# A change to a kernel

A Trainium2 kernel in raw Bass. Each change is traced through the code before it is run; then its result is given, and at the end why.

## The inputs

From the reference program:

~~~python
D_MODEL = 1024
BATCH = 1
SEQ = 256
DEPTH = 4
DEC_BATCH = 8
DEC_SEQ = 1
PAST_LEN = 1024
PAGE_SIZE = 128
N_MIXERS = 3
PLE_DIM = 256
D_FF = 4 * D_MODEL
NORM_EPS = 1e-6
CONV_W = 4
SSD_EXPAND = 2
SSD_D_INNER = SSD_EXPAND * D_MODEL
SSD_HEAD_DIM = 64
SSD_HEADS = SSD_D_INNER // SSD_HEAD_DIM
SSD_GROUPS = 8
SSD_STATE = 128
SSD_CONV_DIM = SSD_D_INNER + 2 * SSD_GROUPS * SSD_STATE
SSD_IN_DIM = SSD_D_INNER + SSD_CONV_DIM + SSD_HEADS
SSD_CHUNK = 128
MOBA_HEADS = 8
MOBA_HEAD_DIM = D_MODEL // MOBA_HEADS
MOBA_BLOCK = 256
MOBA_TOPK = 3
MOBA_QBLOCK = 8
LRU_WIDTH = D_MODEL
LRU_BLOCKS = 8
LRU_BLOCK_W = LRU_WIDTH // LRU_BLOCKS
LRU_C = 8.0
N_SSD_LAYERS = (DEPTH + 2) // 3
N_MOBA_LAYERS = (DEPTH + 1) // 3
N_LRU_LAYERS = DEPTH // 3
N_PAGES = PAST_LEN // PAGE_SIZE
N_POOL_PAGES = (DEC_BATCH * N_PAGES * 5) // 4
kernel_name = 'ssd_moba_rglru_hybrid_step'
~~~

The reference program's inputs, by name, type and shape:

~~~text
x_prompt: float32 [1, 256, 1024]
x_sample: float32 [8, 1, 1024]
state_ssd_conv: float32 [2, 8, 3, 4096]
state_ssd: float32 [2, 8, 32, 64, 128]
cache_k: float32 [1, 80, 128, 8, 128]
cache_v: float32 [1, 80, 128, 8, 128]
page_table: int32 [8, 8]
state_lru_conv: float32 [1, 8, 3, 1024]
state_lru: float32 [1, 8, 1024]
p_prompt: float32 [4, 1, 256, 256]
p_sample: float32 [4, 8, 1, 256]
norm_mix: float32 [4, 1024]
norm_mlp: float32 [4, 1024]
norm_ple: float32 [4, 1024]
norm_final: float32 [1024]
ssd_w_in: float32 [2, 1024, 6176]
ssd_conv_w: float32 [2, 4, 4096]
ssd_conv_b: float32 [2, 4096]
ssd_dt_bias: float32 [2, 32]
ssd_a_log: float32 [2, 32]
ssd_d: float32 [2, 32]
ssd_norm: float32 [2, 2048]
ssd_w_out: float32 [2, 2048, 1024]
moba_w_qkv: float32 [1, 1024, 3072]
moba_w_o: float32 [1, 1024, 1024]
lru_w_in: float32 [1, 1024, 2048]
lru_conv_w: float32 [1, 4, 1024]
lru_conv_b: float32 [1, 1024]
lru_w_a: float32 [1, 8, 128, 128]
lru_b_a: float32 [1, 8, 128]
lru_w_x: float32 [1, 8, 128, 128]
lru_b_x: float32 [1, 8, 128]
lru_lambda: float32 [1, 1024]
lru_w_out: float32 [1, 1024, 1024]
mlp_w_up: float32 [4, 1024, 4096]
mlp_w_down: float32 [4, 4096, 1024]
ple_w_proj: float32 [4, 256, 1024]
ple_w_gate: float32 [4, 1024, 1024]
~~~

## The kernel

This version passes the check below. Parts that the changes do not touch are left out, as marked.

~~~python
from contextlib import ExitStack
import concourse.bass as bass
from concourse import mybir
F32 = mybir.dt.float32
F32R = mybir.dt.float32r
I32 = mybir.dt.int32
BF16 = mybir.dt.bfloat16
ALU = mybir.AluOpType
ACT = mybir.ActivationFunctionType
AX = mybir.AxisListType.X
ds = bass.ds
P = 128
D = 1024
KT = D // P
SEQ = 256
# ... lines 16 to 28 left out
MH = 8
# ... lines 30 to 39 left out
def plan():
    stages, g, col = [], 0, 0
    for i in range(DEPTH):
        if i in SSD_LAYERS:
            mix = [("xbc", 16, 1), ("z", 8, 1), ("ssd_out", 8, 2)]
        elif i == 1:
            mix = [("qkv", 12, 1), ("wo", 4, 1)]
# ... lines 47 to 53 left out
def build_trunk(nc, t_in, t_out):
    stages, total = plan()
    stage = {(s["layer"], s["name"]): s for s in stages}
    ctx = ExitStack()
    with ctx:
# ... lines 59 to 150 left out
        M, m1 = row(0, [("qkv", [P, 3 * MH, T]), ("att", [P, KT, T]), ("rowS", [NB, 3, D])])
        pg, m2 = row(m1, [(f"pg{j}", [P, MH, P]) for j in range(PAGES)])
# ... lines 153 to 155 left out
        ms, m4 = row(x1, [("sR", [32, 1056]),
                          ("qk", [P, NB, MH]), ("gsum", [32, BLOCKS]), ("geq", [32, BLOCKS]), ("gmax", [32, BLOCKS]), ("gbias", [32, BLOCKS]),
                          ("gexp", [32, BLOCKS + 1]), ("gown", [32, 2]), ("gsc", [32, 8]), ("bco", [P, 64]),
                          ("sq0", [P, PAGES, MH]), ("sq1", [P, PAGES, MH])])
        ms["sS"] = at("sS", [P, PAGES, 64], m3)
        for name, shape, off in (("dg", [32, 32], 0), ("ov", [P, 64], 256), ("headsel", [P, 4, MH], 512)):
            ms[name] = at(name, shape, x0 + 4 * MH * P * (PGX + 2) + off)
        pgx = [at(f"pgx{k}", [P, MH, P], x0 + 4 * MH * P * k) for k in range(PGX)]
        pm = at("pm", [P, PAGES, NB, 4 * MH], x0 + 4 * MH * P * PGX)
        vO = [at("vO0", [P, MH, P], x1), at("vO1", [P, MH, P], x0)]
        pgw = [nc.alloc_sbuf_tensor_at(f"pgw{k}", [P, MH, P], F32, offset=w0 + 4 * MH * P * k) for k in range(8)]
        pgr = [raw[2 + k // 2][:].rearrange("p k n -> p (k n)")[:, (k % 2) * MH * P:(k % 2 + 1) * MH * P].rearrange("p (h d) -> p h d", h=MH)
               for k in range(4)]
        early = [t[:] for t in pgw] + pgr + [t[:] for t in pgx]
# ... lines 170 to 235 left out
        s_att, s_pr, s_pm = sem("s_att"), sem("s_pr"), sem("s_pm")
        s_pv = [sem(f"s_pv{c}") for c in range(4)]
        s_vd, s_vo, s_vt = sem("s_vd"), sem("s_vo"), sem("s_vt")
# ... lines 239 to 242 left out
        s_lgl, s_lgt, s_loT, s_loE = sem("s_lgl"), sem("s_lgt"), sem("s_loT"), sem("s_loE")
        block = ctx.enter_context(nc.Block())
        def weights(st):
            i, name = st["layer"], st["name"]
            q = i // 3
            return {
                "xbc": lambda: t_in["ssd_w_in"][q][:, 2048:2048 + CONVD],
                "z": lambda: t_in["ssd_w_in"][q][:, 0:2048],
                "ssd_out": lambda: t_in["ssd_w_out"][q],
                "qkv": lambda: t_in["moba_w_qkv"][0],
                "wo": lambda: t_in["moba_w_o"][0],
                "lru_in": lambda: t_in["lru_w_in"][0],
                "lru_out": lambda: t_in["lru_w_out"][0],
                "up": lambda: t_in["mlp_w_up"][i],
                "down": lambda: t_in["mlp_w_down"][i],
                "gate": lambda: t_in["ple_w_gate"][i],
            }[name]()
        def sweep(eng, st, body, first=0, last=None, peel=False):
            unroll = 8 if st["kq"] == 4 else 4
            n = st["n"] // unroll if last is None else last
            if st["name"] == "qkv" and eng is not nc.sync or st["name"] == "xbc" and eng in (nc.scalar, nc.vector):
                for it in range(first, n):
                    body(it)
                return
            if (peel or st["g0"] == 0) and first == 0:
                body(0)
                first = 1
            if n - first == 1:
                body(first)
            elif n > first:
                with eng.Fori(first, n) as it:
                    body(it)
        def unroll_of(st):
            return 8 if st["kq"] == 4 else 4
        def skewed(eng, n, front, back, mid=lambda g, b: None):
            front(0, 0)
            mid(0, 0)
            front(1, 1)
            back(0, 0)
            mid(1, 1)
            with eng.Fori(1, n // 2) as it:
                front(it * 2, 0)
                back(it * 2 - 1, 1)
                mid(it * 2, 0)
                front(it * 2 + 1, 1)
                back(it * 2, 0)
                mid(it * 2 + 1, 1)
            back(n - 1, 1)
# ... lines 291 to 297 stand in the diff
            return range(max(0, 2 * r - 13), 2 * r - 11) if r >= 6 else range(0)
        def mix_count(i):
            return sum(GROUPS if k in SSD_LAYERS else 4 if k == 2 else 1 for k in range(i + 1))
        def sum_adds(m):
            return 3 * m
        def split_input(n):
            return (pin["pH"], pin["pL"]) if n % 3 == 2 else (xH, xL)
        def is_first(it):
            return isinstance(it, int) and it == 0
        last_bank = (3 + stage[DEPTH - 1, "gate"]["c0"]) % 2
        def gain_col(n):
            return 96 if n == 3 * DEPTH else 32 * (n % 3) + KT * (n // 3)
        @block.sync
        def _(sp):
            def loads(st, first=0, last=None):
                w = weights(st)
                def body(it):
                    for u in range(unroll_of(st)):
                        r = it * unroll_of(st) + u
                        g = r + st["g0"]
                        if not (isinstance(g, int) and g < 4):
                            sp.wait_ge(s_lo, g - 3)
                        if st["kq"] == 1:
                            cols, kq = r * CHUNK, 0
                        else:
                            cols, kq = (it * (unroll_of(st) // st["kq"]) + u // st["kq"]) * CHUNK, u % st["kq"]
                        src = w[kq * D:(kq + 1) * D, ds(cols, CHUNK)]
                        sp.dma_start(raw[u % 4][:], src.rearrange("(k p) n -> p k n", p=P)).then_inc(s_raw[u % 4], 16)
                sweep(sp, st, body, first, last)
            def load_one(st, r):
                sp.wait_ge(s_lo, st["g0"] + r - 3)
                col, kq = r // st["kq"] * CHUNK, r % st["kq"]
                src = weights(st)[kq * D:(kq + 1) * D, col:col + CHUNK]
                sp.dma_start(raw[r % 4][:], src.rearrange("(k p) n -> p k n", p=P)).then_inc(s_raw[r % 4], 16)
            outs = [0]
            def store(dst, src):
                outs[0] += 1
                sp.dma_start(dst, src).then_inc(s_out, 16)
            def stored():
                sp.wait_ge(s_out, 16 * outs[0])
            sp.wait_ge(s_load, 16 * 6)
            for i in range(DEPTH):
                q = i // 3
                if i in SSD_LAYERS:
                    loads(stage[i, "xbc"])
                    loads(stage[i, "z"])
                    out = stage[i, "ssd_out"]
                    load_one(out, 0)
# ... lines 346 to 376 left out
                elif i == 1:
                    loads(stage[i, "qkv"])
# ... lines 379 to 385 left out
                    for hh in range(MH):
# ... lines 387 to 390 left out
                    sp.wait_ge(s_vd, 60)
# ... lines 392 to 408 left out
                if i == 1:
                    for b in range(2):
                        sp.wait_ge(s_kst[b], 32 * MH // 2)
# ... lines 412 to 420 left out
        def _(pe):
# ... lines 422 to 647 left out
            def moba():
                qkv, S_ = M["qkv"], slice(SEQ, T)
                def rows(j, dst):
                    for hh in range(MH):
                        t_ = tr(dst[0:NB, hh // 4, (hh % 4) * P:(hh % 4 + 1) * P], qkv[:, 8 * j + hh, S_], P)
# ... lines 653 to 660 left out
                def after_qkv(it, u):
                    r = it * 4 + u
                    if r == 4:
                        pe.wait_ge(s_ev, stage[1, "qkv"]["c0"] + 4)
# ... lines 665 to 670 left out
                project(stage[1, "qkv"], xH, xL, norm=3, after=after_qkv)
                pe.wait_ge(s_ev, stage[1, "qkv"]["c0"] + 12)
# ... lines 673 to 694 left out
                def front(hh):
                    if hh == 0:
                        pe.wait_ge(s_pr, 5)
                    else:
                        pe.wait_ge(s_msc, hh)
                    for j in range(4):
                        tr(kv_bank[:, j * P:(j + 1) * P], qkv[:, 8 + 8 * (j // 2) + hh, (j % 2) * P:(j % 2 + 1) * P], P)
                    mm(score_bank[:, 0:P], qkv[:, hh, 0:P], qkv[:, 8 + hh, 0:P], start=True, stop=True)
                    mm(score_bank[:, P:3 * P], qkv[:, hh, P:SEQ], qkv[:, 8 + hh, 0:SEQ], start=True, stop=True).then_inc(s_mtp, 1)
                def weights_T(hh):
                    pe.wait_ge(s_mP, hh + 1)
                    if hh:
                        pe.wait_ge(s_mpt, hh)
                    for j in range(3):
                        t_ = tr(pt_bank[:, j * P:(j + 1) * P], mh[f"sc{hh % 2}"][:, j * P:(j + 1) * P], P)
                    t_.then_inc(s_mpT, 1)
                def head_sum(hh):
                    b = hh % 2
                    pe.wait_ge(s_mpt, hh + 1)
                    if hh:
                        pe.wait_ge(s_moe, hh)
                    mm(out_bank[:, 0:SEQ], mh[f"kvt{b}"][:, 2, :], mh[f"pt{b}"][:, 0:SEQ], start=True, stop=False)
                    mm(out_bank[:, P:SEQ], mh[f"kvt{b}"][:, 3, :], mh[f"pt{b}"][:, SEQ:3 * P],
                       start=False, stop=True).then_inc(s_mo, 1)
                def quad(i):
                    n, half = i // 8, i // 2
                    if i % 2 == 0:
                        pe.wait_ge(s_pr, half + 1 if n == 0 else 10)
                    for c in range(4):
                        t = 4 * i + c
                        buf, landed, count = value_slot(t)
                        pe.wait_ge(landed, count)
                        for e in range(2):
                            t_ = mm(A[n][32 * c:32 * c + 32, e, :], pm[:, t % PAGES, half, :],
                                    buf[:, 4 * e:4 * e + 4, :].rearrange("p h d -> p (h d)"),
                                    start=(i % 8 == 0), stop=(i % 8 == 7), skip_group_check=True)
                        t_.then_inc(s_vd, 1)
                def gather(n):
                    pe.wait_ge(s_vo, n + 1)
                    for hh in range(MH):
                        t_ = mm(A[0][:, n, 4 * hh:4 * hh + 4], vO[n][:, hh, :], ms["headsel"][:, :, hh], start=True, stop=True)
                    t_.then_inc(s_vt, 1)
                scores_T(0)
                query(4)
                shares_T(0)
                quad(0)
                front(0)
                quad(1)
                quad(2)
                quad(3)
                weights_T(0)
                query(5)
                head_sum(0)
                front(1)
                weights_T(1)
                quad(4)
                head_sum(1)
                query(6)
                front(2)
                quad(5)
                weights_T(2)
                front(3)
                head_sum(2)
                query(7)
                quad(6)
                weights_T(3)
                head_sum(3)
                front(4)
                quad(7)
                weights_T(4)
                scores_T(1)
# ... lines 766 to 786 stand in the diff
                pe.wait_ge(s_mixl, mix_count(1))
                project(stage[1, "wo"], ao["oH"], ao["oL"])
            def lru():
                def states(it, u):
                    if not (is_first(it) and u == 3):
                        return
                    pe.wait_ge(s_lld, 16 * 4)
                    for k in range(KT):
                        tr(bank[2][:, k * 24:(k + 1) * 24], L["lcst"][:, k * P:(k + 1) * P], 24)
                    for k in range(KT):
                        t_ = tr(bank[2][:, 192 + k * 8:200 + k * 8], L["lst"][:, k * P:(k + 1) * P], 8)
                    t_.then_inc(s_lT, 1)
                def gates(n):
                    pe.wait_ge(s_lc, n + 1)
                    if n == 0:
                        pe.wait_ge(s_lTe, 1)
                    if n >= 2:
                        pe.wait_ge(s_lth, n - 1)
                    mm(A[n % 2][:, 0, 0:T], L["wax"][:, n, :], L["xc"][:, n, :], start=True, stop=True)
                    mm(A[n % 2][:, 1, 0:T], L["wax"][:, 8 + n, :], L["xc"][:, n, :], start=True, stop=True).then_inc(s_lg, 1)
                def after_in(it, u):
                    states(it, u)
                    if not is_first(it) and u > 1:
                        gates(2 * u - 4)
                        gates(2 * u - 3)
                project(stage[2, "lru_in"], xH, xL, norm=6, after=after_in)
                for n in range(4, KT):
                    gates(n)
                def rows(it, u):
                    if u:
                        return
                    pe.wait_ge(s_lth, KT)
                    for k in range(KT):
                        tr(A[0][0:LAST, k // 4, (k % 4) * P:(k % 4 + 1) * P], L["XR"][:, k, 256:256 + LAST], P)
                    for k in range(KT):
                        t_ = tr(A[1][0:9, k // 4, (k % 4) * P:(k % 4 + 1) * P], L["hs"][:, k, 255:T], P)
                    t_.then_inc(s_loT, 1)
                project(stage[2, "lru_out"], lo_["oH"], lo2["oL"], after=rows, pairs=mix_count(1))
            def mlp_ple(i):
                project(stage[i, "up"], xH, xL, norm=3 * i + 1)
                pe.wait_ge(s_ple, 48 * (i + 1))
                pe.wait_ge(s_std, 3 * i + 2)
                for k in range(2):
                    for c in range(2):
                        tr(A[0][:, k, c * P:(c + 1) * P], ml["prow"][:, c, k * P:(k + 1) * P], P)
                    t_ = tr(A[0][:, k, SEQ:T], ml["prow8"][:, k * P:(k + 1) * P], NB)
                t_.then_inc(s_pT, 1)
                def acts(u):
# ... lines 835 to 855 left out
            for i in range(DEPTH):
                if i in SSD_LAYERS:
                    ssd(i, i // 3)
                elif i == 1:
# ... lines 860 to 891 left out
        def _(act):
            fn = nc.scalar.activation
            def split(st, it, u):
                U = unroll_of(st)
                g = it * U + (u + st["g0"])
                if isinstance(g, int) and g + 2 >= total:
                    return
                turn = it * (U // 4) + (st["g0"] // 4 + (u + 2) // 4)
                act.wait_ge(s_raw[(u + 2) % 4], turn * 16 + 16)
                act.wait_ge(s_mm, g + 1)
                fn(whi[u % 2][:], raw[(u + 2) % 4][:], ACT.Copy).then_inc(s_hi, 1)
# ... lines 903 to 905 left out
            def splits(st, evac=None, norm=None, extra=None, held=0):
                def body(it):
                    for u in range(unroll_of(st)):
                        if not (held and it * unroll_of(st) + u >= st["n"] - held):
                            split(st, it, u)
# ... lines 911 to 922 left out
            def splits_out(st, n, after=None):
                def body(it):
                    U, kq_n = unroll_of(st), st["kq"]
                    for u in range(U):
# ... lines 927 to 929 left out
                        split(st, it, u)
# ... lines 931 to 976 left out
            def ssd(i, q):
# ... lines 978 to 997 left out
                split(stage[i, "z"], 0, 0)
# ... lines 999 to 1016 left out
                for r in range(8):
                    if 0 < r < 7:
                        split(z, r // 4, r % 4)
# ... lines 1020 to 1050 left out
                for g in range(GROUPS):
# ... lines 1052 to 1055 left out
                    if g == 1:
                        split(z, 1, 3)
# ... lines 1058 to 1088 left out
            def moba():
                def query_rows(j, src):
                    act.wait_ge(s_rowT, j + 1)
                    fn(M["rowS"][:, j, :], src[0:NB].rearrange("b a n -> b (a n)"), ACT.Copy).then_inc(s_row, 1)
                def key_sums(t):
                    n, j = t // PAGES, t % PAGES
                    act.wait_ge(s_km, t + 1)
                    for hh in range(4):
                        f = fn(pg[f"pg{j}"][:, hh, :], pg[f"pg{j}"][:, hh, :], ACT.Copy, accum_out=ms[f"sq{n % 2}"][:, j, hh:hh + 1])
                    f.then_inc(s_ka, 1)
                def beside_qkv(r, u):
                    if r == 4:
                        query_rows(0, A[0])
                    for t in keys_after(r):
                        key_sums(t)
                splits(stage[1, "qkv"], beside_qkv, norm=3, held=2)
                query_rows(1, G[0])
                query_rows(2, G[1])
                def exponentials(f):
                    act.wait_ge(s_sR, f + 1)
                    o = (G[0], A[1])[f]
                    for b in range(BLOCKS):
                        fn(ms["sR"][:, b * 256:(b + 1) * 256], o[0:32, b // 2, (b % 2) * 256:(b % 2 + 1) * 256], ACT.Exp, scale=SCALE,
                           bias=ms["gbias"][:, b:b + 1], accum_out=ms["gexp"][:, b:b + 1])
                    fn(ms["gexp"][:, BLOCKS:BLOCKS + 1], ms["gown"][:, f:f + 1], ACT.Exp, scale=SCALE, bias=ms["gsc"][:, 2:3]).then_inc(s_sE, 1)
                def weigh(hh):
                    act.wait_ge(s_msc, hh + 1)
                    b = hh % 2
                    sc, nm, rs = mh[f"sc{b}"], mh[f"nm{b}"], mh[f"rs{b}"]
                    fn(sc[:, 0:P], sc[:, 0:P], ACT.Exp, scale=SCALE, bias=nm[:, 0:1], accum_out=rs[:, 0:1])
                    fn(sc[:, P:3 * P], sc[:, P:3 * P], ACT.Exp, scale=SCALE, bias=nm[:, 1:2], accum_out=rs[:, 1:2]).then_inc(s_mex, 1)
                def turned(hh):
                    act.wait_ge(s_mpT, hh + 1)
                    if hh >= 2:
                        act.wait_ge(s_mo, hh - 1)
                    fn(mh[f"pt{hh % 2}"][:], pt_bank[:, 0:3 * P], ACT.Copy).then_inc(s_mpt, 1)
                def summed(n):
                    act.wait_ge(s_vd, 4 * PAGES * (n + 1))
                    fn(vO[n][:].rearrange("p h d -> p (h d)"), A[n][:].rearrange("p a n -> p (a n)"), ACT.Copy).then_inc(s_vo, 1)
                for t in range(keys_after(11)[-1] + 1, NB * PAGES):
                    key_sums(t)
                    if t == 31:
                        exponentials(0)
                    for hh in range(4):
                        if t == (37, 42, 50, 57)[hh]:
                            weigh(hh)
                        if t == (39, 44, 52, 59)[hh]:
                            turned(hh)
                    if t == 61:
                        weigh(4)
# ... lines 1139 to 1153 stand in the diff
                act.wait_ge(s_att, 2)
                fn(ao["oH"][:, :, SEQ:T], M["att"][:, :, SEQ:T], ACT.Copy).then_inc(s_mixh, 1)
                splits_out(stage[1, "wo"], 4)
            def lru():
                st = stage[2, "lru_in"]
                XR, xc, thr, la = L["XR"], L["xc"], L["thr"], L["la"]
                def gate_tanh(k):
                    act.wait_ge(s_lg, k + 1)
                    fn(thr[:, k, :], A[k % 2][:, 0, 0:T], ACT.Tanh, scale=0.5, bias=lsp["bah"][:, k:k + 1])
                    fn(L["thi"][:, k, :], A[k % 2][:, 1, 0:T], ACT.Tanh, scale=0.5, bias=lsp["bxh"][:, k:k + 1]).then_inc(s_lth, 1)
                for u in range(4):
                    split(st, 0, u)
                    if u == 0:
                        root(6)
                    if u:
                        act.wait_ge(s_lgl, u)
                        fn(L["a2"][:, 2 * u - 2:2 * u, :], L["a2"][:, 2 * u - 2:2 * u, :], ACT.Tanh, scale=GELU_A).then_inc(s_lgt, 1)
                halves = (slice(0, 4), slice(4, 8))
                def decay_parts(n):
                    s4 = halves[n]
                    act.wait_ge(s_lla, n + 1)
                    fn(thr[:, s4], la[:, s4], ACT.Tanh, scale=-1.0)
                    fn(L["a2"][:, s4], la[:, s4], ACT.Exp, scale=2.0).then_inc(s_la, 1)
                    fn(la[:, s4], la[:, s4], ACT.Exp).then_inc(s_lb, 1)
                for u in range(4):
                    if u < 3:
                        split(st, 1, u)
                    if u == 0:
                        act.wait_ge(s_lgl, 4)
                        fn(L["a2"][:, 6:8, :], L["a2"][:, 6:8, :], ACT.Tanh, scale=GELU_A).then_inc(s_lgt, 1)
                    act.wait_ge(s_ev, st["c0"] + 4 + u + 1)
                    for k in (2 * u, 2 * u + 1):
                        fn(xc[:, k, 0:SEQ], XR[:, k, 0:SEQ], ACT.Identity, bias=colB[:, 32 + k:33 + k], scale=colB[:, k:k + 1]).then_inc(s_lt0, 1)
                    if u > 1:
                        gate_tanh(2 * u - 4)
                        gate_tanh(2 * u - 3)
                gate_tanh(4)
                gate_tanh(5)
                decay_parts(0)
                gate_tanh(6)
                gate_tanh(7)
                decay_parts(1)
                for n, s4 in enumerate(halves):
                    act.wait_ge(s_lv, n + 1)
                    fn(thr[:, s4], thr[:, s4], ACT.Sqrt).then_inc(s_lsq, 1)
                for n, s4 in enumerate(halves):
                    act.wait_ge(s_ly, n + 1)
                    fn(lo_["oH"][:, s4], xc[:, s4], ACT.Copy).then_inc(s_mixh, 1)
                split(st, 1, 3)
# ... lines 1203 to 1209 left out
            def mlp_ple(i):
# ... lines 1211 to 1220 left out
                def up_body(it):
                    for u in range(4):
                        split(stage[i, "up"], it, u)
# ... lines 1224 to 1234 left out
                for u in range(4):
                    if u == 0:
                        split(stage[i, "gate"], 0, u)
# ... lines 1238 to 1240 left out
                    if u:
                        split(stage[i, "gate"], 0, u)
                    high(3 * i + 3, u)
                    square_of(i + 1, u)
            for i in range(DEPTH):
                if i in SSD_LAYERS:
                    ssd(i, i // 3)
                elif i == 1:
# ... lines 1249 to 1260 left out
        def _(pool):
# ... lines 1262 to 1330 left out
                for k in range(3):
                    gp.tensor_tensor(cp[:, k], taps[:, :, :, k], colC[:, q, k * CT:(k + 1) * CT].unsqueeze(2).to_broadcast([P, CT, NB]), ALU.mult)
                pool.drain()
                gp.tensor_tensor(cp[:, 0], cp[:, 0], cp[:, 1], ALU.add)
                gp.tensor_tensor(cp[:, 2], cp[:, 2], colE[:, q * CT:(q + 1) * CT].unsqueeze(2).to_broadcast([P, CT, NB]), ALU.add)
                pool.drain()
                gp.tensor_tensor(S["spre"][:], cp[:, 0], cp[:, 2], ALU.add).then_inc(s_cp, 1)
                pool.wait_ge(s_dt7, q + 1)
                def scaled(g):
                    n, b = GROUPS * q + g, g % 2
                    pool.wait_ge(s_xd, n + 1)
                    if g >= 2:
                        pool.wait_ge(s_st, n - 1)
                    for c in range(2):
                        f = gp.tensor_tensor(grp[f"xde{b}"][:, c], grp[f"xd{b}"][:, c],
                                             hv2["tm"][:, 4 + c, 4 * g:4 * g + 4].unsqueeze(2).to_broadcast([P, 4, 64]), ALU.mult)
                    f.then_inc(s_xde, 1)
                def build(j):
                    if j < 2:
                        src, m, o = (hv2["rtH"], hv2["rtL"])[j], mask8[:], (smp["xmH"], smp["xmL"])[j][:]
                        side = 0
                    else:
                        half = slice(8 * (j % 2), 8 * (j % 2) + 8)
                        src, m, o = (hv2["rtH"], hv2["rtL"])[j // 2 - 1], mask16[:, half], (bdH, bdL)[j // 2 - 1][:, half, :]
                        side = 1
                    gp.tensor_tensor(o, src[:, side, :].bitcast(F32).unsqueeze(1).to_broadcast([P, 8, P]),
                                     m.unsqueeze(2).to_broadcast([P, 8, P]), ALU.mult).then_inc(s_bd, 1)
                for g in range(GROUPS):
                    scaled(g)
                    if 1 <= g < 7:
                        build(g - 1)
                pool.wait_ge(s_yev, GROUPS * (q + 1))
                for g in range(GROUPS):
                    zz = Z["zs"][:, 2 * g:2 * g + 2, 0:SEQ]
                    gp.tensor_tensor(Z["xbc"][:, 2 * g:2 * g + 2, 0:SEQ], zz, zz, ALU.mult).then_inc(s_gq, 1)
            def moba():
                pool.wait_ge(s_ev, stage[1, "qkv"]["c0"])
                pool.dma_start(ptab[:], t_in["page_table"].rearrange("b j -> (b j)").unsqueeze(0)).then_inc(s_tab, 16)
                pool.wait_ge(s_tab, 16)
                def page(pool_dram, t, buf, landed):
                    pid = pool.value_load(ptab[0:1, ds(t, 1)], min_val=0, max_val=pool_dram.shape[1] - 1)
                    pool.dma_start(buf, pool_dram[0][ds(pid, 1)].rearrange("o t h d -> t (o h) d")).then_inc(landed, 16)
                def key_page(n, j):
                    if not (isinstance(n, int) and n == 0):
                        pool.wait_ge(s_kd, n * PAGES + (j - 7))
                        pool.wait_ge(s_ka, n * PAGES + (j - 7))
                    page(t_in["cache_k"], n * PAGES + j, pg[f"pg{j}"][:], s_pg[j])
                def value_page(t):
# ... lines 1379 to 1384 stand in the diff
                    page(t_in["cache_v"], t, buf, landed)
                for j in range(PAGES):
                    key_page(0, j)
                with gp.Fori(1, 3) as it:
                    for j in range(PAGES):
                        key_page(it, j)
                pool.wait_ge(s_mm, stage[1, "qkv"]["g0"] + 12)
                pool.wait_ge(s_lo, stage[1, "wo"]["g0"])
                for n in range(3, NB):
                    for j in range(PAGES):
                        key_page(n, j)
                        m = 8 * (n - 5) + j
                        if n < 5:
                            value_page(8 * (n - 3) + j)
                        elif m % 3 < 2:
                            value_page(16 + 2 * (m // 3) + m % 3)
                    if n == 3:
                        gp.memset(pm[:], 0.0).then_inc(s_pm, 1)
                for t in range(32, NB * PAGES):
                    value_page(t)
            def lru():
                pool.wait_ge(s_ev, stage[2, "lru_in"]["c0"])
                pool.dma_start(L["lcst"][:], t_in["state_lru_conv"][0].rearrange("b k c -> (b k) c")).then_inc(s_lld, 16)
                pool.dma_start(L["lst"][:], t_in["state_lru"][0]).then_inc(s_lld, 16)
                pool.dma_start(L["wax"][:, 0:8, :], t_in["lru_w_a"][0].rearrange("n c d -> c n d")).then_inc(s_lld, 16)
                pool.dma_start(L["wax"][:, 8:16, :], t_in["lru_w_x"][0].rearrange("n c d -> c n d")).then_inc(s_lld, 16)
            def mlp_ple(i):
                pool.wait_ge(s_stored, i + 1)
                pool.wait_ge(s_ev, stage[i, "up"]["c0"])
                pool.dma_start(ml["wp"][:], t_in["ple_w_proj"][i].rearrange("(k p) n -> p k n", p=P)).then_inc(s_ple, 16)
                pool.dma_start(ml["prow"][:], t_in["p_prompt"][i][0].rearrange("(c t) d -> t c d", c=2)).then_inc(s_ple, 16)
                pool.dma_start(ml["prow8"][:], t_in["p_sample"][i].rearrange("b s d -> (b s) d")).then_inc(s_ple, 16)
                c0 = stage[i, "up"]["c0"]
                def square(r, b):
                    pool.wait_ge(s_ev, r + (c0 + 1))
                    if not (isinstance(r, int) and r < 2 and i == 0):
                        pool.wait_ge(s_aL, r + (16 * i - 1))
                    gp.tensor_tensor(ml[f"ac{b}"][:], ml[f"rl{b}"][:], ml[f"rl{b}"][:], ALU.mult).then_inc(s_ac, 1)
                square(0, 0)
                square(1, 1)
                with gp.Fori(1, 8) as it:
                    square(it * 2, 0)
                    square(it * 2 + 1, 1)
                squares(3 * i + 2)
                if i + 1 in SSD_LAYERS:
                    ssd_loads(i + 1)
                add_squares(i + 1)
            ssd_loads(0)
            pool.wait_ge(s_xl, 4)
            add_squares(0)
            for i in range(DEPTH):
                if i in SSD_LAYERS:
                    ssd(i, i // 3)
                elif i == 1:
# ... lines 1439 to 1444 left out
        def _(dve):
            V = nc.vector
            def split(st, it, u):
                g = it * unroll_of(st) + (u + st["g0"])
                if isinstance(g, int) and g + 2 >= total:
                    return
                dve.wait_ge(s_hi, g + 3)
                V.tensor_tensor(wlo[u % 2][:], raw[(u + 2) % 4][:], whi[u % 2][:].bitcast(F32), ALU.subtract).then_inc(s_lo, 1)
# ... lines 1453 to 1459 left out
            def evacs(st, evac, first=None, norm=None, extra=None, after=None, held=0):
                kq_n, U = st["kq"], unroll_of(st)
                def body(it):
                    for u in range(U):
# ... lines 1464 to 1471 left out
                        if not (held and r >= st["n"] - held):
                            split(st, it, u)
# ... lines 1474 to 1508 left out
            def evacs_out(st, add, n):
                kq_n, U = st["kq"], unroll_of(st)
                def body(it):
                    for u in range(U):
# ... lines 1513 to 1521 left out
                        split(st, it, u)
# ... lines 1523 to 1573 left out
            def ssd(i, q):
# ... lines 1575 to 1614 left out
                split(z, 0, 0)
# ... lines 1616 to 1653 left out
                for r in range(8):
                    if r == 0:
                        z_out(1)
                        split(z, 0, 1)
                    elif r > 1:
                        z_out(r)
                        if r < 7:
                            split(z, r // 4, r % 4)
# ... lines 1662 to 1704 left out
                for g in range(GROUPS):
# ... lines 1706 to 1710 left out
                    if g == 1:
                        split(z, 1, 3)
# ... lines 1713 to 1772 left out
            def moba():
                qkv, att = M["qkv"], M["att"]
                def qkv_out(r, p):
                    V.tensor_tensor(qkv[:, ds(r * 2, 2), :], G[p][:, :, 0:T], bc(rstd[:], 2), ALU.mult).then_inc(s_ev, 1)
                def key_scores(t):
# ... lines 1778 to 1784 left out
                    for hh in range(4, MH):
# ... lines 1786 to 1800 left out
                evacs(stage[1, "qkv"], None, qkv_out, norm=3, after=beside_qkv, held=2)
                S_ = slice(SEQ, T)
                V.tensor_reduce(ms["headsel"][:].rearrange("p m h -> p (m h)"), ident[:].rearrange("p (c r) -> p r c", c=4), AX, ALU.add)
                V.tensor_tensor(ms["qk"][:], qkv[:, 0:8, S_].rearrange("p h b -> p b h"), qkv[:, 8:16, S_].rearrange("p h b -> p b h"), ALU.mult)
# ... lines 1805 to 1838 left out
                def spread(f):
# ... lines 1840 to 1843 left out
                    for m in range(4):
                        V.tensor_copy(pm[:, :, 4 * f + m, MH * m:MH * m + MH],
                                      o[:, 0:256].rearrange("p (j c) -> p j c", j=PAGES)[:, :, m * MH:(m + 1) * MH]).then_inc(s_pr, 1)
                    V.tensor_copy(ms["bco"][:, 32 * f:32 * f + 32], o[:, 256:288]).then_inc(s_pr, 1)
                def scores(hh):
                    dve.wait_ge(s_mtp, hh + 1)
                    b = hh % 2
                    if hh >= 2:
                        dve.wait_ge(s_mo, hh - 1)
                        dve.wait_ge(s_kst[b], 16 * hh - 16 * b)
                    sc, mx, nm = mh[f"sc{b}"], mh[f"mx{b}"], mh[f"nm{b}"]
                    V.tensor_copy(mh[f"kvt{b}"][:], kv_bank.rearrange("p (j d) -> p j d", j=4))
                    V.tensor_tensor(sc[:], score_bank[:, 0:3 * P], amask[:], ALU.add)
                    dve.drain()
                    V.tensor_reduce(mx[:, 0:1], sc[:, 0:P], AX, ALU.max)
                    V.tensor_reduce(mx[:, 1:2], sc[:, P:3 * P], AX, ALU.max)
                    dve.drain()
                    V.tensor_scalar(nm[:], mx[:], -SCALE, None, ALU.mult).then_inc(s_msc, 1)
                def shares(hh):
                    dve.wait_ge(s_mex, hh + 1)
                    b = hh % 2
                    sc, rs, ri = mh[f"sc{b}"], mh[f"rs{b}"], mh[f"ri{b}"]
                    V.reciprocal(ri[:], rs[:])
                    dve.drain()
                    V.tensor_scalar(sc[:, 0:P], sc[:, 0:P], ri[:, 0:1], None, ALU.mult)
                    V.tensor_scalar(sc[:, P:3 * P], sc[:, P:3 * P], ri[:, 1:2], None, ALU.mult).then_inc(s_mP, 1)
                def head_out(hh):
                    dve.wait_ge(s_mo, hh + 1)
                    V.tensor_copy(att[:, hh, 0:SEQ], out_bank[:, 0:SEQ]).then_inc(s_moe, 1)
                for t in range(keys_after(11)[-1] + 1, NB * PAGES):
                    key_scores(t)
                    if t == 31:
                        block_parts(0)
                    if t == 32:
                        normalised(0)
                    if t == 33:
                        spread(0)
                    for hh in range(4):
                        if t == (36, 41, 49, 56)[hh]:
                            scores(hh)
                        if t == (38, 43, 51, 58)[hh]:
                            shares(hh)
                        if t == (42, 50, 57, 60)[hh]:
                            head_out(hh)
                    if t == 60:
                        scores(4)
                    if t == 62:
                        shares(4)
                block_parts(1)
# ... lines 1893 to 1910 stand in the diff
                V.tensor_tensor(ao["oL"][:, :, 0:SEQ], att[:, :, 0:SEQ], ao["oH"][:, :, 0:SEQ].bitcast(F32), ALU.subtract)
                dve.wait_ge(s_vt, 2)
                V.tensor_tensor(att[:, :, S_].rearrange("p h (n m) -> p n h m", n=2), A[0][:, :, 0:4 * MH].rearrange("p n (h m) -> p n h m", m=4),
                                ms["ov"][:].rearrange("p (n m h) -> p n h m", n=2, m=4), ALU.add)
                dve.drain().then_inc(s_att, 1)
                dve.wait_ge(s_mixh, 2)
                V.tensor_tensor(ao["oL"][:, :, S_], att[:, :, S_], ao["oH"][:, :, S_].bitcast(F32), ALU.subtract).then_inc(s_mixl, 1)
                evacs_out(stage[1, "wo"], add_h, 4)
            def lru():
                st = stage[2, "lru_in"]
                XR, xc, la, Gt, ga = L["XR"], L["xc"], L["la"], L["Gt"], L["a2"]
                def gelu_in(u):
                    pair = slice(2 * u, 2 * u + 2)
                    V.tensor_tensor(ga[:, pair], Gt[:, pair], Gt[:, pair], ALU.mult)
                    dve.drain()
                    V.tensor_scalar(ga[:, pair], ga[:, pair], GELU_B, 1.0, ALU.mult, ALU.add)
                    dve.drain()
                    V.tensor_tensor(ga[:, pair], ga[:, pair], Gt[:, pair], ALU.mult).then_inc(s_lgl, 1)
                def gelu_out(u):
                    pair = slice(2 * u, 2 * u + 2)
                    dve.wait_ge(s_lgt, u + 1)
                    V.scalar_tensor_tensor(Gt[:, pair], ga[:, pair], 1.0, Gt[:, pair], ALU.add, ALU.mult)
                def sample_conv():
                    dve.wait_ge(s_lT, 1)
                    V.tensor_copy(L["lstT"][:], bank[2][:, 0:192].rearrange("p (k s) -> p k s", s=24))
                    V.tensor_copy(L["lh0"][:], bank[2][:, 192:256].rearrange("p (k b) -> p k b", b=8)).then_inc(s_lTe, 1)
                    dve.drain()
                    for k in range(3):
                        V.tensor_tensor(L["lpr"][:, :, :, k], L["lstT"][:].rearrange("p t (b k) -> p t b k", k=3)[:, :, :, k],
                                        colB[:, k * KT:(k + 1) * KT].unsqueeze(2).to_broadcast([P, KT, NB]), ALU.mult)
                    dve.drain()
                    V.tensor_reduce(L["lspre"][:], L["lpr"][:], AX, ALU.add)
                    dve.drain()
                    V.tensor_tensor(L["lspre"][:], L["lspre"][:], colB[:, 32:40].unsqueeze(2).to_broadcast([P, KT, NB]), ALU.add)
                    dve.drain()
                for u in range(4):
                    split(st, 0, u)
                    if u == 0:
                        rms(6)
                        V.memset(L["XR"][:, :, 0:3], 0.0)
                    dve.wait_ge(s_mm, st["g0"] + u + 1)
                    V.tensor_tensor(Gt[:, 2 * u:2 * u + 2, :], G[(u + st["c0"]) % 2][:, :, 0:T], bc(rstd[:], 2), ALU.mult).then_inc(s_ev, 1)
                    dve.drain()
                    gelu_in(u)
                    if u:
                        gelu_out(u - 1)
                halves = (slice(0, 4), slice(4, 8))
                thr, thi, hs = L["thr"], L["thi"], L["hs"]
# ... lines 1959 to 1964 left out
                for u in range(4):
                    dve.wait_ge(s_mm, st["g0"] + 4 + u + 1)
                    V.tensor_tensor(XR[:, 2 * u:2 * u + 2, 3:3 + T], G[(u + st["c0"]) % 2][:, :, 0:T], bc(rstd[:], 2), ALU.mult).then_inc(s_ev, 1)
                    if u < 3:
                        split(st, 1, u)
# ... lines 1970 to 2004 left out
                split(st, 1, 3)
# ... lines 2006 to 2017 left out
            def mlp_ple(i):
# ... lines 2019 to 2035 left out
                for r in range(4):
                    if r == 0:
                        split(st, 0, r)
# ... lines 2039 to 2050 left out
                    if r in (1, 2):
                        split(st, 0, r)
                    if r == 3:
                        low(3 * i + 3, r)
                        split(st, 0, r)
            for i in range(DEPTH):
                if i in SSD_LAYERS:
                    ssd(i, i // 3)
                elif i == 1:
# ... lines 2060 to 2096 left out
~~~

## The check

Each version is built for the chip and then run in the instruction-level simulator with its race detector on. The run must end, and the outputs must be finite and agree with the reference within bounds. A version can fail by a data race, a semaphore race, a deadlock, NaN or inf, wrong values, a read of memory that it has not written, or a refusal by the build. The simulator fills memory that was never written with NaN and refuses most reads of bytes that still belong to an earlier tile. The race detector takes semaphore waits and drains, with what follows from them, as order. Queue order serves between TensorE's matmuls and transposes, except in the row-tile case below; on another engine it does not order a compute instruction's write after an earlier compute instruction's read, whatever the distance. It also counts as data races, when nothing orders them, two engines on one PSUM bank and 32-partition quadrant, reads included; two matmuls from different row tiles of one tiling mode into one bank and quadrant; and two Pool instructions in which different Q7 cores both read or both write the same 16 partitions, the cores being counted from each operand's start partition. A wait on an engine's compute instruction covers its earlier compute instructions. Most reads of SBUF or PSUM bytes last written under another tensor's name are refused, padding included.

## Change 1, to the kernel above

~~~diff
--- before.py
+++ after.py
@@ -291,7 +291,7 @@
         def value_slot(t):
             if 48 <= t < 56:
                 return pg[f"pg{t - 48}"][:], s_pg[t - 48], 16 * (NB + 1)
-            return early[t % 16], s_pv[t // 4 % 4], 64 * (t // 16 + 1)
+            return early[(t + 8) % 16 if 32 <= t < 48 else t % 16], s_pv[t // 4 % 4], 64 * (t // 16 + 1)
         def query_bank(n):
             return A[n % 2] if n < 4 else A[1]
         def keys_after(r):
@@ -766,21 +766,21 @@
                 head_sum(4)
                 front(5)
                 shares_T(1)
+                weights_T(5)
+                front(6)
                 quad(8)
-                weights_T(5)
+                head_sum(5)
                 quad(9)
-                head_sum(5)
-                front(6)
+                weights_T(6)
+                front(7)
                 quad(10)
-                weights_T(6)
+                head_sum(6)
+                gather(0)
                 quad(11)
-                head_sum(6)
-                front(7)
-                gather(0)
+                weights_T(7)
                 quad(12)
-                weights_T(7)
+                head_sum(7)
                 quad(13)
-                head_sum(7)
                 quad(14)
                 quad(15)
                 gather(1)
@@ -1139,15 +1139,17 @@
                     if t == 62:
                         turned(4)
                 exponentials(1)
-                for hh in range(5, MH):
-                    weigh(hh)
-                    turned(hh)
-                    if hh == 5:
-                        act.wait_ge(s_pr, 10)
-                        summed(0)
-                    if hh > 5:
-                        act.wait_ge(s_vd, 36)
-                        split(stage[1, "qkv"], 2, hh - 4)
+                weigh(5)
+                turned(5)
+                act.wait_ge(s_pr, 10)
+                summed(0)
+                weigh(6)
+                turned(6)
+                weigh(7)
+                turned(7)
+                act.wait_ge(s_vd, 44)
+                split(stage[1, "qkv"], 2, 2)
+                split(stage[1, "qkv"], 2, 3)
                 act.wait_ge(s_att, 1)
                 fn(ao["oH"][:, :, 0:SEQ], M["att"][:, :, 0:SEQ], ACT.Copy).then_inc(s_mixh, 1)
                 summed(1)
@@ -1379,6 +1381,10 @@
                     if 48 <= t < 56:
                         pool.wait_ge(s_kd, t + 9)
                         pool.wait_ge(s_ka, t + 9)
+                    elif 32 <= t < 40:
+                        pool.wait_ge(s_vd, t - 7)
+                    elif t >= 40:
+                        pool.wait_ge(s_vd, t - 23)
                     elif t >= 16:
                         pool.wait_ge(s_vd, t - 15)
                     buf, landed, _ = value_slot(t)
@@ -1893,18 +1899,21 @@
                 head_out(4)
                 scores(5)
                 normalised(1)
+                shares(5)
                 spread(1)
-                shares(5)
+                scores(6)
+                head_out(5)
+                shares(6)
+                scores(7)
+                shares(7)
+                head_out(6)
+                dve.wait_ge(s_vd, 48)
+                split(stage[1, "qkv"], 2, 2)
+                head_out(7)
                 ov = ms["ov"][:].rearrange("p (b h) -> p b h", h=MH)
-                for hh in range(6, MH):
-                    head_out(hh - 1)
-                    scores(hh)
-                    shares(hh)
-                    dve.wait_ge(s_vd, 40)
-                    split(stage[1, "qkv"], 2, hh - 4)
-                head_out(7)
                 V.tensor_tensor(ov, qkv[:, 16:24, S_].rearrange("p h b -> p b h"), ms["bco"][:].rearrange("p (b h) -> p b h", h=MH), ALU.mult)
                 dve.drain().then_inc(s_att, 1)
+                split(stage[1, "qkv"], 2, 3)
                 for b in range(2):
                     dve.wait_ge(s_kst[b], 16 * MH)
                 dve.wait_ge(s_mixh, 1)
~~~

### Trace

**Step 1. Hunks in order.**
- `value_slot`: t = 32..47 moves to `early[(t + 8) % 16]`. The landing semaphore `s_pv[t // 4 % 4]` and the count are kept.
- PE tail: `weights_T`, `front`, `head_sum`, `gather(0)` and quads 8 to 13 are reordered. It touches A, `pt_bank`, `kv_bank`, `score_bank`, `out_bank`.
- - ACT tail: the loop is unrolled, both qkv splits now come after `turned(7)`, and the wait goes from `s_vd` 36 to 44.
- Pool `value_page`: new waits, t-7 for 32..39 and t-23 for t >= 40 outside 48..55.
- DVE tail: reordered, the split wait goes from 40 to 48, and split (2,3) follows the `s_att` drain.

**Step 2. Which buffer each value page uses.** `early` is `pgw` 0..7, `pgr` 8..11 (raw[2], raw[3]), then `pgx` from 12. Pages 0..15 use 0..15, and 16..31 use 0..15. Pages 32..39 now use (40..47)%16 = 8..15, and 40..47 use 0..7. Pages 48..55 use `pg`, and 56..63 use 8..15.

Are the buffers free when overwritten? PE raises `s_vd` once per page in order.
- Page 16 waits 1, so page 0 is read.
- Page 32 reuses slot 8 of page 24 and waits 25; page 39 waits 32, and page 31 is read.
- Page 40 reuses slot 0 of page 16 and waits 17; page 47 waits 24, and page 23 is read.
- Page 56 reuses slot 8 of page 32 and waits 33; page 63 waits 40, and page 39 is read.

Every overwrite is ordered after its last reader.

**Step 3. The splits over `pgw`.** The old waits of 36 and 40, with pages 32..39 in `pgw` 0..7, fit `whi` over 0..3 and `wlo` over 4..7. The allocation lines are left out. Now pages 40..43 lie in 0..3, so `act.wait_ge(s_vd, 44)` covers the writes to `whi`. Pages 44..47 lie in 4..7, and `dve.wait_ge(s_vd, 48)` covers `wlo`. Splits (2,2) and (2,3) read raw[0] and raw[1], which are not value slots. Raw[2] and raw[3] are last used by pages 56..59, and sync's `wait_ge(s_vd, 60)` still matches.

**Step 4. PE, DVE and ACT order: can it block?**
- PE `weights_T(5)` needs `s_mP` 6 from `shares(5)`, which follows `weigh(5)`; DVE has no PE dependence beyond `shares_T(1)`, already issued.
- `front(6)` needs `s_msc` 6, given by `scores(5)`.
- `quad(8)` needs `s_pr` 10 from `spread(1)`, which precedes `scores(6)`.
- `head_sum(5)` needs `s_mpt` 6 and `s_moe` 5; both come.
- `weights_T(6)` needs `shares(6)`, after `head_out(5)`, which needs `head_sum(5)`, issued earlier.
- `front(7)` needs `s_msc` 7 from `scores(6)`.
- `head_sum(6)` needs `turned(6)` and `s_moe` 6 from `head_out(5)`.
- `gather(0)` needs `s_vo` 1. ACT runs `summed(0)` before `weigh(6)`, with `s_vd` 32 long reached.
- `weights_T(7)` needs `shares(7)`, which follows `scores(7)` and `weigh(7)`.
- DVE `head_out(6)` needs `head_sum(6)`. `s_vd` 48 needs `quad(11)`, whose only value waits are on landings.
- `head_sum(7)` needs `s_moe` 7 from `head_out(6)` and `s_mpt` 8 from `turned(7)`; ACT reaches that before its `s_vd` 44 wait.

No cycle appears.

**Step 5. Banks and overwrites in the new order.** `front(6)` rewrites `kv_bank` and `score_bank` after `s_msc` 6, by which `scores(5)` has read both. `weights_T(6)` rewrites `pt_bank` after `s_mpt` 6. `scores(6)` rewrites `kvt0` and `sc0`: its `s_mo` 5 puts `head_sum(4)` behind, and that in turn followed `turned(4)`. `scores(7)` needs `s_mo` 6, met by `head_sum(5)`. `gather(0)` writes A[0] after ACT's copy, through `s_vo`. Quads 8 onward write A[1], which `exponentials(1)` reads; the wait on `s_pr` 10 follows the shares derived from it. The printed lines hold here.

**Step 6. Landing counts.** `s_pv[2]` carries pages 8..11, 24..27, 40..43 and 56..59. PE waits 64, 128, 192, 256. The wait for 192 identifies pages 40..43 only if every increment of pages 56..59 is ordered after that wait, or after all the increments of pages 40..43. Does each round wait for the previous one?
- Round 0 to 1: page 24 waits `s_vd` 9, so PE has passed `s_pv[2] >= 64`.
- Round 1 to 2: page 40 itself waits only 17, but Pool has already waited 32 at page 39. PE is past 128.
- For `s_pv[0]`, page 32 waits 25, past PE's 128 at page 16.
- Round 2 to 3: page 56 waits `t - 23` = 33. That says page 32 was multiplied, in `quad(8)`. PE meets `s_pv[2] >= 192` only at page 40, in `quad(10)`.

**Step 7. Does something else order it?** Pool waits at pages 48..55 are `s_kd` and `s_ka`, up to 64, which concern keys, not value pages 40..43. `s_vd` 33 to 36 at pages 56..59 implies landings on `s_pv[0]` only. No Pool wait requires `s_pv[2]` at 192, or `s_vd` 41. So with 40..43 still in flight, page 56 may be issued. If pages 40..42 give 48 and page 56 gives 16, the count is 128 + 64 = 192 and PE reads slot 3 while page 43 may not have landed.

Does queue order help? The Trainium skill's page on DMA says that completion is not ordered between DMAs, on one queue included, and that two DMAs in flight on one semaphore can fill each other's count. So it does not. The old wait, t-15 = 41 at page 56, placed PE beyond the 192 wait. The new wait is right for the buffer but drops that second duty.

**Step 8. The neighbour.** `s_pv[3]` has the same fault: page 60 waits 37, while PE's 192 for pages 44..47 comes at `quad(11)`. `s_pv[0]` and `s_pv[1]` have no fourth round, since 48..55 use `s_pg`, so they are clean.

**Step 9. Weighing.** Buffer reuse, split waits and queue orders close. What remains is PE's wait `s_pv[2] >= 192`, which increments from pages 56..59 can meet in place of those from 40..43, with `s_pv[3]` alike. The missing order does not depend on timing, so a detector working from waits should see it. The consequent unordered read of `pgw` is the same fault seen from memory, and ranks second. The forecast is a semaphore race.

Verdict before the run: it fails with a semaphore race (chance of passing: 9 in 100).

### Result

The version failed with a semaphore race.

~~~text
SemaphoreRace: PE (I-5210) waits for semaphore $232 s_pv2 >= 192, which can be met by Pool (I-15960) (incremented it to 144), Pool (I-15975) (incremented it to 160), Pool (I-15990) (incremented it to 176), Pool (I-16005) (incremented it to 192) and also by Pool (I-15990) (incremented it to 176), Pool (I-16005) (incremented it to 192), Pool (I-16208) (incremented it to 208), Pool (I-16223) (incremented it to 224): on hardware the wait may pass after either.
~~~

## Trying a fix

Steps 6 to 8 found it: PE's `s_pv2 >= 192` awaits pages 40 to 43 (Pool, 144 to 192), while pages 56 and 57 (208, 224) may fill it. Pages 56 to 63 need `s_vd` at t-15, which also mends `s_pv3`; the t-23 branch must end before 48.

~~~diff
--- before.py
+++ after.py
@@ -1384,5 +1384,5 @@
                     elif 32 <= t < 40:
                         pool.wait_ge(s_vd, t - 7)
-                    elif t >= 40:
+                    elif 40 <= t < 48:
                         pool.wait_ge(s_vd, t - 23)
                     elif t >= 16:
~~~

Pages 56 to 59 now wait for `s_vd` 41 to 44 and pages 60 to 63 for 45 to 48, so PE has passed each wait for 192 before the next round is issued. Those counts come from `quad(10)` and `quad(11)`, whose pages are already issued, so no cycle should arise. Buffers and byte totals are unchanged. The remaining risk is a fault of the reordered tail in lines left out, such as the overlays or the key stores. Chance of passing: 87 in 100.

The patched version passed the check.

The pass confirms the race on `s_pv[2]` is gone. That `s_pv[3]` had it too rests on the code; the patched version was not run on a chip. The patch cures the fault but gives up the earlier issue of pages 56 to 63, which return to waits 41 to 48, where buffer reuse needs only 33 to 40. Separate landing semaphores for those pages would be another place to mend.

## Why change 1 failed

The deciding rule is the check's: no other set of increments may satisfy a semaphore wait. An increment that the wait did not count is safe when it is ordered after the wait, or after the increments that the wait counted. Before the change, t-15 served both buffer reuse and this order. The Trainium skill's DMA page reports stale data when two DMAs in flight share one semaphore, so a chip could read a `pgw` slot too early. That harm was not run.

The trace in hindsight. The forecast was right, and steps 6 and 7 decided it. Step 7's example set, 40..42 plus 56, differs from the set the message lists, likely 42, 43, 56 and 57, but both reach the count. Step 8's twin is not in the message; by the code it is real, and the patched version orders it as well, with page 60 waiting for `s_vd` 45. The unordered `pgw` read that step 9 ranked second would follow from the same early wait, and no run reported it by itself. Step 3 rested on left-out allocation lines for `whi` and `wlo`; the patched version's pass leaves its conclusion standing.

To carry over. When a change remaps DMA buffers and relaxes the reuse waits to match, check for each landing semaphore that the wait before a later round's DMA still proves that the consumer has passed its wait for the previous round, or that every DMA of that round has landed; a wait that is enough for the buffer may not be enough for the semaphore.
